# A change to a kernel

A Trainium2 kernel in raw Bass. Each change is traced through the code before it is run; then its result is given, and at the end why.

## The inputs

From the reference program:

~~~python
D_MODEL = 1024
BATCH = 1
SEQ = 512
DEPTH = 2
HEAD_DIM = 64
Q_BLOCK = 128
ROPE_THETA = 10000.0
NORM_EPS = 1e-6
A_HEADS = 4
A_V_DIM = 2 * HEAD_DIM
B_HEADS = 8
B_PATTERNS = ((128, 1), (512, 4), (2048, 16))
C_HEADS = 4
C_NOPE_DIM = 64
C_ROPE_DIM = 32
C_V_DIM = 128
C_Q_RANK = 384
C_KV_RANK = 256
D_HEADS = 4
D_HEAD_DIM = 128
MIX_WIDTH = A_HEADS * A_V_DIM + B_HEADS * HEAD_DIM
EVEN_WIDTHS = (A_HEADS * 2 * HEAD_DIM, A_HEADS * 2 * HEAD_DIM, A_HEADS * A_V_DIM,
               B_HEADS * HEAD_DIM, B_HEADS * HEAD_DIM, B_HEADS * HEAD_DIM)
ODD_WIDTHS = (C_Q_RANK, C_KV_RANK, C_ROPE_DIM,
              D_HEADS * D_HEAD_DIM, D_HEADS * D_HEAD_DIM, D_HEADS * D_HEAD_DIM)
EVEN_IN = 3072
ODD_IN = 2208
D_FF = 2816
CONV_WIDTH = 3
N_EVEN = (DEPTH + 1) // 2
N_ODD = DEPTH // 2
kernel_name = "hybrid_diff_dilated_mla_stickbreak_trunk"
_drawn_inputs = setup_inputs
def setup_inputs(seed: int = 0) -> dict:
    key = jax.random.key(seed)
    ks = iter(jax.random.split(key, 32))
    def dense(shape, fan_in):
        return jax.random.normal(next(ks), shape, jnp.float32) * (fan_in ** -0.5)
    def gain(shape):
        return 1.0 + 0.02 * jax.random.normal(next(ks), shape, jnp.float32)
    def small(shape, std):
        return std * jax.random.normal(next(ks), shape, jnp.float32)
    return {
        "x": jax.random.normal(next(ks), (BATCH, SEQ, D_MODEL), jnp.float32),
        "mix_norm_g": gain((DEPTH, D_MODEL)),
        "ffn_norm_g": gain((DEPTH, D_MODEL)),
        "final_norm_g": gain((D_MODEL,)),
        "ab_w_in": dense((N_EVEN, D_MODEL, EVEN_IN), D_MODEL),
        "a_lambda_q1": small((N_EVEN, HEAD_DIM), 0.1),
        "a_lambda_k1": small((N_EVEN, HEAD_DIM), 0.1),
        "a_lambda_q2": small((N_EVEN, HEAD_DIM), 0.1),
        "a_lambda_k2": small((N_EVEN, HEAD_DIM), 0.1),
        "a_subln_g": gain((N_EVEN, A_V_DIM)),
        "ab_w_out": dense((N_EVEN, MIX_WIDTH, D_MODEL), MIX_WIDTH),
        "cd_w_in": dense((N_ODD, D_MODEL, ODD_IN), D_MODEL),
        "c_q_norm_g": gain((N_ODD, C_Q_RANK)),
        "c_w_uq": dense((N_ODD, C_Q_RANK, C_HEADS * (C_NOPE_DIM + C_ROPE_DIM)), C_Q_RANK),
        "c_kv_norm_g": gain((N_ODD, C_KV_RANK)),
        "c_w_ukv": dense((N_ODD, C_KV_RANK, C_HEADS * (C_NOPE_DIM + C_V_DIM)), C_KV_RANK),
        "cd_w_out": dense((N_ODD, MIX_WIDTH, D_MODEL), MIX_WIDTH),
        "ffn_w_up": dense((DEPTH, D_MODEL, 2 * D_FF), D_MODEL),
        "ffn_conv_w": dense((DEPTH, CONV_WIDTH, D_FF), CONV_WIDTH),
        "ffn_conv_b": small((DEPTH, D_FF), 0.01),
        "ffn_w_down": dense((DEPTH, D_FF, D_MODEL), D_FF),
    }
def setup_inputs(seed=0):
    import zlib
    import numpy as np
    out = dict(_drawn_inputs(seed))
    spreads = {}
    factors = {'ffn_norm_g': 2.963,
     'final_norm_g': 2.995,
     'a_lambda_q1': 8.0,
     'a_subln_g': 4.072,
     'c_q_norm_g': 8.0,
     'c_kv_norm_g': 8.0,
     'ffn_conv_b': 8.0}
    for name, (base, spread) in spreads.items():
        noise = np.random.default_rng([zlib.crc32(name.encode()), seed]).standard_normal(out[name].shape)
        drawn = base * np.exp(spread * noise) if base else spread * noise
        out[name] = __import__('jax').numpy.asarray(drawn.astype(out[name].dtype))
    for name, factor in factors.items():
        out[name] = (out[name] * factor).astype(out[name].dtype)
    return out
~~~

## The kernel

This version passes the check below. Parts that the changes do not touch are left out, as marked.

~~~python
import math
from contextlib import ExitStack
import concourse.bass as bass
from concourse import mybir
SEQ, DM, DFF = 512, 1024, 2816
NT = SEQ // 128
KT = DM // 128
FT = DFF // 128
UNIT = 2048
LO_COLS = 512
IN_COLS = 4 * 384
EPS = 1e-6
LAM_INIT = 0.8 - 0.6 * math.exp(-0.3 * 0)
W_IN0 = 0
W_OUT0 = W_IN0 + 16
W_UP0 = W_OUT0 + 4
# ... lines 17 to 20 left out
W_C = W_D23 + 2
W_UQ = W_C + 3
W_UKV = W_UQ + 1
W_OUT1 = W_UKV + 1
W_UP1 = W_OUT1 + 4
W_DN1 = W_UP1 + FT
W_ALL = W_DN1 + FT // 2
# ... lines 28 to 30 left out
def trunk_program(nc, x_in, weights, consts, masks, vectors, gains, out):
# ... lines 32 to 34 left out
    n_tiles = W_ALL
    with ExitStack() as ctx:
        def sb(name, shape, dt=f32):
            return ctx.enter_context(nc.sbuf_tensor(name, shape, dt))
        def sem(name):
            return ctx.enter_context(nc.semaphore(name))
# ... lines 41 to 43 left out
        w_raw = sb("w_raw", [128, 2, UNIT])
        w_hi = sb("w_hi", [128, 2, UNIT], f32r)
        w_lo = sb("w_lo", [128, 2, UNIT], f32r)
# ... lines 47 to 87 left out
        rstd_in = sb("rstd_in", [128, 4])
# ... lines 89 to 105 left out
        ps = ctx.enter_context(nc.psum_tensor("ps", [128, 8, 512], f32))
        x_loaded = [sem(f"x_loaded{t}") for t in range(NT)]
        ident_loaded, cst_loaded, vec_loaded, mask_loaded = sem("ident_loaded"), sem("cst_loaded"), sem("vec_loaded"), sem("mask_loaded")
        gain_loaded, out_stored = sem("gain_loaded"), sem("out_stored")
        w_loaded = [sem("w_loaded0"), sem("w_loaded1")]
# ... lines 111 to 117 stand in the diff
        src_ready = sem("src_ready")
        turned, turn_hi, turn_lo = sem("turned"), sem("turn_hi"), sem("turn_lo")
        part_low, part_sum = sem("part_low"), sem("part_sum")
        head_high, head_low = sem("head_high"), sem("head_low")
        rope_ready, qk_turned, qT_ready, kT_ready = sem("rope_ready"), sem("qk_turned"), sem("qT_ready"), sem("kT_ready")
        scores_ready, max_ready, exp_ready, mult_ready = sem("scores_ready"), sem("max_ready"), sem("exp_ready"), sem("mult_ready")
        pT_ready, pT_copied, pv_ready, o_ready = sem("pT_ready"), sem("pT_copied"), sem("pv_ready"), sem("o_ready")
        mix_ready = sem("mix_ready")
        conv_started, conv_done, silu_ready = [[sem(f"{n}{l}") for l in range(2)] for n in
                                               ("conv_started", "conv_done", "silu_ready")]
        val_bank_free = [sem(f"val_bank_free{l}") for l in range(2)]
        act_hi, act_lo = [[sem(f"{n}{l}") for l in range(2)] for n in ("act_hi", "act_lo")]
        half_turned, half_hi, half_lo, early_added = sem("half_turned"), sem("half_hi"), sem("half_lo"), sem("early_added")
        d_k, latent_sum, dv_copied, c_copied, c_squared, c_turned, c_hi, c_lo, q_scaled, kv_scaled, c_roped = (
            sem(n) for n in ("d_k", "latent_sum", "dv_copied", "c_copied", "c_squared", "c_turned", "c_hi", "c_lo",
                             "q_scaled", "kv_scaled", "c_roped"))
        d_q, d_scores, d_soft, d_sp, d_arg, d_exp, d_turned, d_copied, d_pv, d_out = (
            sem(n) for n in ("d_q", "d_scores", "d_soft", "d_sp", "d_arg", "d_exp", "d_turned", "d_copied", "d_pv", "d_out"))
        front_added, front_squared, front_scaled, rstd_ready = (
            sem(n) for n in ("front_added", "front_squared", "front_scaled", "rstd_ready"))
        act_own, dve_own, pool_own = sem("act_own"), sem("dve_own"), sem("pool_own")
# ... lines 139 to 163 left out
        FIRST_BANK = (6, 7, 2, 3)
# ... lines 165 to 190 left out
        def _(sp):
            def load(m, slot, used=UNIT):
                sp.dma_start(w_raw[:, slot, 0:used], weights[m, :, 0:used]).then_inc(w_loaded[slot], 16)
            sp.dma_start(cst[:, 0:C_CMUL], consts[:, 0:C_CMUL]).then_inc(ident_loaded, 16)
            sp.dma_start(w_raw[:, 0, 0:768], weights[0, :, 0:768]).then_inc(first_loaded, 16)
            sp.dma_start(w_raw[:, 0, 768:IN_COLS], weights[0, :, 768:IN_COLS]).then_inc(w_loaded[0], 16)
            load_x(sp, 1)
            load_x(sp, 2)
            load(1, 1, IN_COLS)
# ... lines 200 to 203 left out
            with sp.Fori(1, n_tiles // 2) as j:
                for slot in range(2):
                    sp.wait_ge(w_lo_ready, 2 * j + slot - 1)
                    sp.dma_start(w_raw[:, slot, :].unsqueeze(1),
                                 weights[ds(2 * j + slot, 1), :, :].rearrange("m p n -> p m n"))\
                      .then_inc(w_loaded[slot], 16)
            if n_tiles % 2:
                sp.wait_ge(w_lo_ready, n_tiles - 2)
                load(n_tiles - 1, (n_tiles - 1) % 2)
# ... lines 213 to 218 left out
        def _(pool):
            own = Own(pool, pool_own)
            def split_lo(m, slot, used=UNIT, step=LO_COLS):
                pool.wait_ge(w_hi_ready, m + 1)
                for c in range(0, used, step):
                    cols = slice(c, c + step)
                    ins = pool.tensor_tensor(w_lo[:, slot, cols], w_raw[:, slot, cols],
                                             w_hi[:, slot, cols].bitcast(f32), ALU.subtract)
                ins.then_inc(w_lo_ready, 1)
            def split_range(a, b):
                b = min(b, n_tiles)
                if a >= b:
                    return
                if a % 2:
                    split_lo(a, 1)
                    a += 1
                if b - a >= 2:
                    with pool.Fori(0, (b - a) // 2) as j:
                        for slot in range(2):
                            split_lo(2 * j + (a + slot), slot)
                if (b - a) % 2:
                    split_lo(b - 1, 0)
            def rope_tile(g, t):
                pool.wait_ge(part_sum, 4 * g + (t + 1))
                src = y[:, t, ds(384 * g, 256)].rearrange("p (m d) -> p m d", m=4)
                t1, t2 = (tmp[:, j, 256 * (t % 2):256 * (t % 2) + 256].rearrange("p (m d) -> p m d", m=4) for j in range(2))
                cos, sin = (tab[:, t, :].unsqueeze(1).broadcast_to([128, 4, 64]) for tab in (cos64, sin64))
                own.mark(pool.tensor_tensor(t1, src, cos, ALU.mult))
                own.mark(pool.tensor_tensor(t2[:, :, 0:32], src[:, :, 32:64], sin[:, :, 0:32], ALU.mult))
                own.link(pool.tensor_tensor(t2[:, :, 32:64], src[:, :, 0:32], sin[:, :, 32:64], ALU.mult))
                q_dst, k_dst = stage_q(t), stage_k(t)
                pool.tensor_tensor(q_dst, t1[:, 0:2, :], t2[:, 0:2, :], ALU.add).then_inc(rope_ready, 1)
                k1, k2 = (tt[:, 2:4, :].unsqueeze(2).broadcast_to([128, 2, 2, 64]) for tt in (t1, t2))
                pool.tensor_tensor(k_dst, k1, k2, ALU.add).then_inc(rope_ready, 1)
            pool.wait_ge(cst_loaded, 16)
            for t in range(2):
                rope_tile(0, t)
            pool.tensor_copy(ident_bf[:, :], ident).then_inc(masks_ready, 1)
            pool.wait_ge(mask_loaded, 16)
            pool.tensor_copy(mask_bf[:, :], masks_f32).then_inc(masks_ready, 1)
            with pool.Fori(1, 8) as g:
                end = own.loop(g - 1, 7, 12)
                pool.wait_ge(qk_turned, 3 * g)
                for t in range(NT):
# ... lines 263 to 270 stand in the diff
            pool.wait_ge(c_copied, 8)
            kr4 = kr.unsqueeze(2)
# ... lines 273 to 281 left out
            for t in range(NT):
# ... lines 283 to 286 left out
                own.mark(pool.tensor_tensor(t1, q4, c4, ALU.mult))
                own.mark(pool.tensor_tensor(t2[:, :, 0:16], q4[:, :, 16:], s4[:, :, 0:16], ALU.mult))
# ... lines 289 to 295 stand in the diff
            def split_hi(slot, fill, used=UNIT):
                sc.wait_ge(w_loaded[slot], 16 * fill)
                sc.activation(w_hi[:, slot, 0:used], w_raw[:, slot, 0:used], ACT.Copy).then_inc(w_hi_ready, 1)
            def split_piece(m, a, b, last):
                sc.wait_ge(w_loaded[m % 2], 16 * (m // 2 + 1))
                ins = sc.activation(w_hi[:, m % 2, a:b], w_raw[:, m % 2, a:b], ACT.Copy)
                if last:
                    ins.then_inc(w_hi_ready, 1)
            def split_after(n):
                if n + 2 < n_tiles:
                    sc.wait_ge(mm_done, 4 * (n + 1))
                    split_hi(n % 2, n // 2 + 2)
            def split_after_in_loop(i, n0):
                sc.wait_ge(mm_done, 8 * i + 4 * (n0 + 1))
                split_hi(n0 % 2, i + (n0 // 2 + 2))
# ... lines 311 to 320 left out
            def inverse_root(a, b):
# ... lines 322 to 324 left out
                sc.activation(sd[:, a:b], sd[:, a:b], ACT.Exp, scale=-0.5).then_inc(sd_ready, 1)
# ... lines 326 to 335 left out
            def turn_tile(t):
                for g in range(2):
                    b = 2 * t + g
                    sc.wait_ge(turned, 8 * turns[0] + b + 1)
                    sc.activation(hT_hi[:, 4 * g:4 * g + 4, t * 128:(t + 1) * 128],
                                  ps[:, b, :].rearrange("p (j n) -> p j n", j=4), ACT.Copy).then_inc(turn_hi, 1)
# ... lines 342 to 345 left out
            def norm(k, n):
# ... lines 347 to 351 left out
                split_hi(n % 2, n // 2 + 2)
# ... lines 353 to 359 left out
                split_hi((n + 1) % 2, (n + 1) // 2 + 2)
# ... lines 361 to 363 left out
            def half_high(count, bank, place, t):
                sc.wait_ge(half_turned, count)
                sc.activation(hT_hi[:, place:place + 4, t * 128:(t + 1) * 128],
                              ps[:, bank, :].rearrange("p (j n) -> p j n", j=4), ACT.Copy).then_inc(half_hi, 1)
            def late_half(l):
                n0, place = (W_OUT1, 0) if l else (W_OUT0, 4)
                for t in range(NT):
                    if t == 3:
                        sc.wait_ge(mm_done, 4 * (n0 + 2))
                        split_hi((n0 + 1) % 2, (n0 + 1) // 2 + 2)
                    half_high(8 * l + 5 + t, t, place, t)
            def head_highs(g, between=None):
                for m in range(2):
                    if m and between:
                        between()
                    rows = slice(64 * m, 64 * m + 64)
                    sc.wait_ge(qk_turned, 3 * g + 2 * m + 1)
                    sc.activation(q_split[rows, m, :], ps[rows, 2, :], ACT.Copy, scale=0.125).then_inc(head_high, 1)
                    sc.wait_ge(qk_turned, 3 * g + 2 + m)
                    sc.activation(k_high[:, m, :], ps[:, m, :], ACT.Copy).then_inc(head_high, 1)
            def copy_low(g, u, bank):
                sc.wait_ge(mm_done, 8 * g + (u + 1))
                sc.activation(y[:, u, ds(384 * g, 384)], ps[:, bank, 0:384], ACT.Copy, scale=rstd_in[:, u:u + 1])\
# ... lines 387 to 405 left out
            def copy_pair(g, i):
# ... lines 407 to 410 left out
                sc.activation(probsT[:, i % 2, 0:w], ps[:, MIX_BANK[i], 0:w], ACT.Copy).then_inc(pT_copied, 2)
            def attention_a(g):
# ... lines 413 to 417 left out
                split_hi(0, g + 3, IN_COLS)
# ... lines 419 to 429 left out
                split_hi(1, g + 3, IN_COLS)
                copy_low(g + 2, 1, 5)
                head_highs(g + 1, lambda: copy_pair(g, 3))
            def copy_turned(g, k):
# ... lines 434 to 437 left out
                sc.activation(probsT[:, m, 0:w], ps[:, 2 + m, 0:w], ACT.Copy).then_inc(pT_copied, 1)
            def attention_b(g, more):
# ... lines 440 to 463 stand in the diff
                        if k in (7, 8):
                            copy_low(g + 2, k - 7, k - 3)
                if more:
                    head_highs(g + 1)
                if more == "last":
                    sc.wait_ge(mm_done, 8 * g + 16)
                    split_hi(1, g + 3, UNIT)
            def attention_c(h, g):
                for s in range(2):
                    sc.wait_ge(qk_turned, 24 + 4 * (g - 8) + 2 * s + 1)
                    sc.activation(qk[0:96, s, :], ps[0:96, 4 + 2 * s, :], ACT.Copy, scale=96 ** -0.5)\
                      .then_inc(qT_ready, 1)
                for k in range(9):
                    if k < 8:
                        exp_unit("C", g, k)
                    if EARLY_FILL[g].get(k - 1) == 3:
                        split_after(W_OUT1)
                    if k >= 1:
                        copy_turned(g, k - 1)
            def mlp(l, n0):
                n1 = n0 + FT
                def pair(i, before_last_split=None):
                    for s in range(2):
                        sc.wait_ge(mm_done, 8 * i + 4 * n0 + 2 * s + 2)
                        col = V_CONV + l * FT * 4 + 4 * s
                        sc.activation(qk[:, s, :], ps[:, s, :], ACT.Identity,
                                      scale=vec[:, ds(8 * i + (col + 2), 1)],
# ... lines 491 to 499 left out
                def first_highs():
                    sc.wait_ge(val_bank_free[l], 2 + 4)
                    for u in (0, 2):
                        sc.activation(first_hi[:, u:u + 2, :], act[:, u:u + 2, :], ACT.Copy).then_inc(act_hi[l], 2)
# ... lines 504 to 507 left out
                def halves(u0, kt, slot, count=4):
                    sc.activation(hT_hi[:, 4 * slot + u0:4 * slot + u0 + count, :], act[:, ds(kt, count), :], ACT.Copy)\
# ... lines 510 to 512 left out
                for j in range(4):
                    sc.wait_ge(mm_done, 4 * (n1 + j + 1))
                    split_hi(j % 2, (n1 + j) // 2 + 2)
# ... lines 516 to 520 left out
                with sc.Fori(0, 2) as i:
                    for b in range(2):
                        sc.wait_ge(mm_done, 8 * i + 4 * (n1 + b + 5))
                        split_hi(b, i + ((n1 + 4) // 2 + 2))
                        halves(0, 8 * i + (2 + 4 * b), b)
                sc.wait_ge(mm_done, 4 * (n1 + 9))
                split_hi(0, (n1 + 8) // 2 + 2)
# ... lines 528 to 530 left out
            def gained_high(b):
                t, g = b // 2, b % 2
                sc.wait_ge(turned, b + 1)
                for j in range(4):
                    ins = sc.activation(hT_hi[:, 4 * g + j, t * 128:(t + 1) * 128],
                                        ps[:, FIRST_TURN[t] + g, 128 * j:128 * j + 128], ACT.Copy,
                                        scale=cst[:, C_GAIN + 4 * g + j:C_GAIN + 4 * g + j + 1])
# ... lines 538 to 547 left out
            sc.activation(w_hi[:, 0, 768:IN_COLS], w_raw[:, 0, 768:IN_COLS], ACT.Copy).then_inc(w_hi_ready, 1)
# ... lines 549 to 561 left out
            sc.preload_act_table_set("natural_log_exp_and_others")
            sc.wait_ge(mm_done, 1)
            split_hi(0, 2, IN_COLS)
# ... lines 565 to 573 stand in the diff
            with sc.Fori(0, 4) as g:
                attention_a(g)
            for g, more in ((4, "first"), (5, "next"), (6, "last"), (7, "")):
                attention_b(g, more)
            sc.preload_act_table_set("sqrt_and_others")
            late_half(0)
            norm(1, W_OUT0 + 2)
# ... lines 581 to 586 left out
            def d_query(h):
                sc.wait_ge(mm_done, 4 * ((W_DQK, W_DQK + 1, W_D23, W_D23 + 1)[h]) + 2)
                sc.activation(qk[:, h, :], ps[:, (0, 2, 4, 4)[h], :], ACT.Copy, scale=128 ** -0.5).then_inc(d_q, 1)
# ... lines 590 to 602 left out
            def turned_high(c):
                sc.wait_ge(c_turned, c + 1)
                sc.activation(hT_hi[:, c, :], ps[:, C_BANK[c], :], ACT.Copy, scale=vec[:, V_CG + c:V_CG + c + 1])\
                  .then_inc(c_hi, 1)
            for n in range(17):
                if n < 16:
# ... lines 609 to 613 left out
                    own.link(sc.activation(tmp[:, m, 0:w], tmp[:, m, 0:w], ACT.Exp, scale=-1.0))
# ... lines 615 to 618 left out
                    if n >= 3:
                        sc.wait_ge(d_turned, n - 2)
                    sc.activation(probs[:, m, 0:w], d_sums[:, m, 0:w], ACT.Exp).then_inc(d_exp, 1)
# ... lines 622 to 634 stand in the diff
                        square_latent(c_fill(what)[0])
                if n == 11:
                    sc.wait_ge(mm_done, 4 * (W_C + 1))
                    split_piece(W_C + 2, 0, 1440, True)
                if n == 13:
                    inverse_root(0, 4)
                if n == 15:
                    sc.wait_ge(mm_done, 4 * (W_C + 2))
                    split_piece(W_UQ, 0, 1152, True)
# ... lines 644 to 647 left out
            split_piece(W_UKV, 0, 1536, True)
# ... lines 649 to 652 left out
            for t in range(NT):
                half_high(8 + t + 1, O_BANK[t], 4, t)
# ... lines 655 to 659 left out
            norm(3, W_OUT1 + 2)
# ... lines 661 to 669 left out
            for t in range(NT):
# ... lines 671 to 679 left out
                sc.activation(final[:, t, 0:512], final[:, t, 0:512], ACT.Copy, scale=rstd[:, t:t + 1])\
                  .then_inc(front_scaled, 1)
        @block.vector
        def _(ve):
# ... lines 684 to 687 left out
            def variance(a, b, scale, last=True):
                ins = ve.tensor_scalar(var[:, a:b], ss[:, a:b], scale, EPS, ALU.mult, ALU.add)
                if last:
# ... lines 691 to 694 left out
            def rsqrt(a, b, out=rstd):
                ve.wait_ge(sd_ready, roots[0])
                cols = slice(a, b)
# ... lines 698 to 701 left out
            def refine(a, b):
                ve.wait_ge(sd_ready, roots[0])
                cols = slice(a, b)
                own.link(ve.tensor_tensor(rs_a[:, cols], sd[:, cols], sd[:, cols], ALU.mult))
                own.link(ve.scalar_tensor_tensor(rs_a[:, cols], rs_a[:, cols], -0.5, var[:, cols], ALU.mult, ALU.mult))
                own.link(ve.scalar_tensor_tensor(rstd[:, cols], rs_a[:, cols], 1.5, sd[:, cols], ALU.add, ALU.mult))
            def split_lo(m, slot, used=UNIT):
# ... lines 709 to 714 stand in the diff
                hi = hT_hi[:, 4 * g:4 * g + 4, t * 128:(t + 1) * 128]
                ve.tensor_tensor(hT_lo[:, 4 * g:4 * g + 4, t * 128:(t + 1) * 128],
                                 ps[:, b, :].rearrange("p (j n) -> p j n", j=4), hi.bitcast(f32),
                                 ALU.subtract).then_inc(turn_lo, 1)
            def add_to_x(n, t):
                ve.wait_ge(mm_done, 4 * n + X_STEPS[t])
                part = x[:, t, 512:1024]
                ve.tensor_tensor(part, part, ps[:, 4 + t, :], ALU.add).then_inc(x_done, 1)
# ... lines 723 to 760 left out
            def head_lows(g):
                for m in range(2):
                    rows, other = slice(64 * m, 64 * m + 64), slice(64 - 64 * m, 128 - 64 * m)
                    ve.wait_ge(head_high, 4 * g + 2 * m + 1)
                    ve.scalar_tensor_tensor(q_split[other, m, :], ps[rows, 2, :], 0.125, q_split[rows, m, :].bitcast(f32),
                                            ALU.mult, ALU.subtract).then_inc(head_low, 1)
                    ve.wait_ge(head_high, 4 * g + 2 * m + 2)
# ... lines 768 to 774 stand in the diff
                ve.wait_ge(mm_done, 8 * g + (u + 1))
                ve.wait_ge(part_low, 4 * (g - 1) + (u - 3))
                dst = y[:, u - 4, ds(384 * g, 384)]
                ve.scalar_tensor_tensor(dst, ps[:, 4 + u % 2, 0:384], rstd_in[:, u - 4:u - 3], dst, ALU.mult, ALU.add)\
                  .then_inc(part_sum, 1)
            def half_low(count, bank, place, t):
                ve.wait_ge(half_hi, count)
                hi = hT_hi[:, place:place + 4, t * 128:(t + 1) * 128]
                ve.tensor_tensor(hT_lo[:, place:place + 4, t * 128:(t + 1) * 128],
                                 ps[:, bank, :].rearrange("p (j n) -> p j n", j=4), hi.bitcast(f32),
                                 ALU.subtract).then_inc(half_lo, 1)
# ... lines 786 to 790 left out
            def late_half(l):
                for t in range(NT):
                    if t == 3:
                        add_early(W_OUT1 if l else W_OUT0, 7)
                    half_low(8 * l + 5 + t, t, 0 if l else 4, t)
# ... lines 796 to 835 left out
            def attention_a(g):
# ... lines 837 to 840 left out
                split_lo(2 * g + 4, 0, IN_COLS)
# ... lines 842 to 854 left out
                split_lo(2 * g + 5, 1, IN_COLS)
# ... lines 856 to 859 left out
            def attention_b(g, more, between={}):
                for k in range(9):
                    if more and k in PART_ADD:
# ... lines 863 to 871 stand in the diff
                        heads_out("B", g, g, (k - 4) // 2)
                    if not more and k in OUT_ADD:
# ... lines 874 to 883 stand in the diff
                    add_early(W_OUT0, 0)
                if more:
# ... lines 886 to 888 left out
            def attention_c(h, g):
                for s in range(2):
                    ve.wait_ge(qk_turned, 24 + 4 * (g - 8) + 2 * s + 2)
                    ve.tensor_copy(qk[0:96, 2 + s, :], ps[0:96, 5 + 2 * s, :]).then_inc(kT_ready, 1)
                    if s == 0:
                        add_early(W_OUT1, 4 * (g - 8), 2)
                for k in range(11):
# ... lines 896 to 900 left out
                    if f is not None:
                        add_early(W_OUT1, f)
            def late_first(n, t):
                ve.wait_ge(mm_done, 4 * n + (1, 2, 3, 6)[t])
                part = x[:, t, 0:512]
                ve.tensor_tensor(part, part, ps[:, t, :], ALU.add)
            def mlp(l, n0):
                ve.sem_inc(val_bank_free[l], 2)
# ... lines 909 to 925 left out
                def first_lows():
                    for u in (0, 2):
                        ve.wait_ge(act_hi[l], u + 2)
                        ve.tensor_tensor(first_lo[:, u:u + 2, :], act[:, u:u + 2, :], first_hi[:, u:u + 2, :].bitcast(f32),
                                         ALU.subtract).then_inc(act_lo[l], 2)
# ... lines 931 to 935 left out
                def lows_of(done, u0, kt, slot, count=4):
                    ve.wait_ge(act_hi[l], done)
                    places = slice(4 * slot + u0, 4 * slot + u0 + count)
                    ve.tensor_tensor(hT_lo[:, places, :], act[:, ds(kt, count), :], hT_hi[:, places, :].bitcast(f32),
                                     ALU.subtract).then_inc(act_lo[l], count)
# ... lines 941 to 947 left out
                for t in range(NT):
                    part = x[:, t, 0:512]
                    ins = ve.tensor_tensor(part, part, ps[:, t, :], ALU.add)
# ... lines 951 to 956 left out
            ve.memset(ones[:, :], 1.0).then_inc(ones_ready, 1)
            def gained_low(b):
                t, g = b // 2, b % 2
                ve.wait_ge(turn_hi, b + 1)
                for j in range(4):
                    hi = hT_hi[:, 4 * g + j, t * 128:(t + 1) * 128]
                    ins = ve.scalar_tensor_tensor(hT_lo[:, 4 * g + j, t * 128:(t + 1) * 128],
                                                  ps[:, FIRST_TURN[t] + g, 128 * j:128 * j + 128],
                                                  cst[:, C_GAIN + 4 * g + j:C_GAIN + 4 * g + j + 1],
                                                  hi.bitcast(f32), ALU.mult, ALU.subtract)
                ins.then_inc(turn_lo, 1)
            def first_part_low(cols, made):
                ve.tensor_tensor(w_lo[:, 0, cols], w_raw[:, 0, cols], w_hi[:, 0, cols].bitcast(f32),
                                 ALU.subtract).then_inc(made, 1)
            ve.wait_ge(first_loaded, 16)
            ve.tensor_copy(w_hi[:, 0, 0:768], w_raw[:, 0, 0:768]).then_inc(first_high, 1)
            ve.wait_ge(first_high, 1)
            first_part_low(slice(0, 768), first_low)
            ve.wait_ge(ident_loaded, 16)
            gained_low(0)
            ve.wait_ge(w_hi_ready, 1)
            first_part_low(slice(768, IN_COLS), w_lo_ready)
# ... lines 979 to 981 left out
            ve.tensor_copy(w_hi[:, 1, 0:IN_COLS], w_raw[:, 1, 0:IN_COLS]).then_inc(w_hi_ready, 1)
            gained_low(4)
            gained_low(5)
            split_lo(1, 1, IN_COLS)
# ... lines 986 to 996 left out
            rsqrt(0, 4, rstd_in)
            ve.sem_inc(scale_ready, 1)
            copy_whole(0)
            copy_whole(1)
# ... lines 1001 to 1008 stand in the diff
                own.mark(ve.tensor_tensor(t1, src, cos, ALU.mult))
                own.mark(ve.tensor_tensor(t2[:, :, 0:32], src[:, :, 32:64], sin[:, :, 0:32], ALU.mult))
# ... lines 1011 to 1016 left out
            split_lo(3, 1, IN_COLS)
# ... lines 1018 to 1021 left out
            own.link(ve.tensor_tensor(neg_lam[:, :], lam_s[:, 3:4], lam_s[:, 2:3], ALU.subtract))
# ... lines 1023 to 1033 left out
            def sub_norms(first, steps):
                return {k: lambda n=first + j: sub_norm(n // 4, n % 4) for j, k in enumerate(steps)}
            between = {4: {3: lambda: refine(0, 16), **sub_norms(0, range(4, 9))}, 5: sub_norms(5, range(9)),
                       6: sub_norms(14, range(2))}
            for g, more in ((4, "first"), (5, "next"), (6, "last"), (7, "")):
                attention_b(g, more, between.get(g, {}))
            late_half(0)
            norm(1, W_OUT0 + 2)
# ... lines 1042 to 1065 left out
            def turned_low(c):
                ve.wait_ge(c_hi, c + 1)
                ve.scalar_tensor_tensor(hT_lo[:, c, :], ps[:, C_BANK[c], :], vec[:, V_CG + c:V_CG + c + 1],
                                        hT_hi[:, c, :].bitcast(f32), ALU.mult, ALU.subtract).then_inc(c_lo, 1)
            for n in range(16):
# ... lines 1071 to 1076 left out
                ve.tensor_tensor(sp_, ps[:, m, 0:w], sp_, ALU.subtract).then_inc(d_arg, 1)
# ... lines 1078 to 1100 left out
            for t in range(NT):
                ve.wait_ge(mm_done, 4 * (W_C + 2) + 2 * t + 2)
# ... lines 1103 to 1106 left out
            for t in range(NT):
                ve.wait_ge(mm_done, 4 * W_UKV + t + 1)
                kv = ps[:, UKV_BANK[t]:UKV_BANK[t] + 2, 0:384].rearrange("p c (h d) -> p c h d", h=2)
                ve.tensor_scalar(k_tok[:, t, :].rearrange("p (c h d) -> p c h d", c=2, h=2)[:, :, :, 0:64],
# ... lines 1111 to 1116 stand in the diff
                attention_c(g - 8, g)
            late_half(1)
            norm(3, W_OUT1 + 2)
# ... lines 1120 to 1129 left out
            for t in range(NT):
# ... lines 1131 to 1133 left out
                at = slice(t, t + 1)
# ... lines 1135 to 1147 left out
        def _(pe):
            PASSES = ((hT_hi, w_hi), (hT_hi, w_lo), (hT_lo, w_hi))
# ... lines 1150 to 1170 left out
            def last_two(n, a_part, b_part, b_ready=None, a_bank=4, a_ready=None):
                for step in ("A0", "A1", "A2", "B0", "B1", "A3", "x0", "B2", "x1", "B3"):
# ... lines 1173 to 1177 left out
                    k0, first = a_part if step[0] == "A" else b_part
                    if a_ready and step[0] == "A":
                        a_ready(t)
                    slot = (n + (step[0] == "B")) % 2
                    if step == "A0":
                        pe.wait_ge(w_lo_ready, n + 1)
                    if step == "B0":
                        pe.wait_ge(w_hi_ready, n + 2)
# ... lines 1186 to 1188 left out
                    for k, m in products:
                        if step == "B0" and (k, m) == (0, 1):
                            pe.wait_ge(w_lo_ready, n + 2)
                        h, w = PASSES[m]
                        bank = t + (4 if step[0] == "B" else a_bank)
                        ins = pe.matmul(ps[:, bank, :], h[:, k0 + k, t * 128:(t + 1) * 128],
                                        w[:, slot, k * 512:(k + 1) * 512], start=first and (k, m) == products[0],
# ... lines 1196 to 1199 left out
            def first_tile(tile):
                slot = tile % 2
                pe.wait_ge(w_hi_ready, tile + 1)
                for half, s in ((0, 0), (0, 1), (1, 0), (1, 1)):
# ... lines 1204 to 1211 left out
                    for k, m in products:
                        if half == 0 and s == 0 and (k, m) == (0, 1):
                            pe.wait_ge(w_lo_ready, tile + 1)
# ... lines 1215 to 1219 left out
                        ins = pe.matmul(ps[:, s, 256 * half:256 * half + 256],
                                        w[:, slot, k * 256 + 128 * s:k * 256 + 128 * s + 128],
# ... lines 1222 to 1225 left out
                    elif s == 0:
# ... lines 1227 to 1229 left out
            def tokens_tile(slot, first, last, k0, nk, width, banks, before=None, offset=0, inc=1):
                for t in range(NT):
                    if before:
                        before(t)
                    for k in range(nk):
                        for n, (h, w) in enumerate(PASSES):
                            ins = pe.matmul(ps[:, banks[t], 0:width], h[:, k0 + k, t * 128:(t + 1) * 128],
                                            w[:, slot, k * width:(k + 1) * width],
                                            start=first and k == 0 and n == 0,
                                            stop=last and k == nk - 1 and n == 2)
                    ins.then_inc(mm_done, inc)
            def channels(slot, s, bank, pitch=256):
                for k in range(KT):
                    for n, (h, w) in enumerate(PASSES):
                        ins = pe.matmul(bank, w[:, slot, k * pitch + 128 * s:k * pitch + 128 * s + 128], h[:, k:k + 1, :],
# ... lines 1245 to 1256 left out
                    ins = pe.transpose(ps[:, bank, 128 * j:128 * j + 128], source(t, j), ident)
                ins.then_inc(half_turned, 1)
            def early_turn(l, t):
                if l == 0:
                    pe.wait_ge(src_ready, t + 1)
                    if t < 2:
                        pe.wait_ge(part_sum, 4 * 7 + t + 3)
                    else:
                        pe.wait_ge(half_lo, t - 1)
                    turn_half(half_source(0, True), t, 4 + t % 2)
                else:
                    pe.wait_ge(kv_scaled, (1, 1, 3, 3)[t])
                    turn_half(half_source(1, True), t, O_BANK[t])
            def early_product(l, n0, place, f, bank=None):
                c, t = f // 4, f % 4
                if t == 0:
                    pe.wait_ge(w_lo_ready, n0 + c + 1)
# ... lines 1274 to 1285 left out
            def project_late(l):
                n0, place, last_group = (W_OUT1, 0, 9) if l else (W_OUT0, 4, 7)
# ... lines 1288 to 1302 left out
            def part_product(g, u, bank, passes, first, last):
                half, t = u // 4, u % 4
                for k in range(4):
                    for n in passes:
                        h_, w_ = PASSES[n]
                        ins = pe.matmul(ps[:, bank, 0:384], h_[:, 4 * half + k, t * 128:(t + 1) * 128],
                                        w_[:, half, k * 384:(k + 1) * 384], start=first and k == 0 and n == passes[0],
                                        stop=last and k == 3 and n == passes[-1])
                if last:
                    ins.then_inc(mm_done, 1)
            def part(g, u):
                if u % 4 == 0:
                    pe.wait_ge(w_lo_ready, 2 * g + (u // 4 + 1))
                if u < 2:
                    pe.wait_ge(part_sum, 4 * (g - 1) + (u + 3))
                elif u < 6:
                    pe.wait_ge(part_low, 4 * (g - 1) + (u - 1))
                else:
                    pe.wait_ge(part_sum, 4 * g + (u - 5))
                part_product(g, u, 4 + u % 2, (0, 1, 2), True, True)
            def turn_probs(kind, g, k):
                i, m, w = unit(k)
                if kind == "B":
                    pe.wait_ge(mult_ready, 8 * (g - 4) + k + 1)
# ... lines 1327 to 1376 left out
            def attention_a(g):
                scores("A", g, 0)
                part(g + 1, 3)
                scores("A", g, 1)
                part(g + 1, 4)
                scores("A", g, 2)
                part(g + 1, 5)
                turn_pair(g, 0)
                scores("A", g, 3)
                part(g + 1, 6)
                pair_values(g, 0)
                scores("A", g, 4)
                part(g + 1, 7)
                turn_pair(g, 1)
                scores("A", g, 5)
                part(g + 2, 0)
# ... lines 1393 to 1396 left out
                part(g + 2, 1)
# ... lines 1398 to 1401 left out
                part(g + 2, 2)
                pair_values(g, 3)
            def attention_b(g, more):
                for k in range(10):
                    if k < 8:
                        scores("B", g, k)
                    if k == 9 and more:
                        turn_qk(g + 1)
                    if more and k in NEXT_PART:
                        part(g + 1, NEXT_PART[k])
                    if more == "last":
# ... lines 1413 to 1415 left out
                    elif more and k in PART_AFTER:
                        part(g + 2, PART_AFTER[k])
                    if not more and k in OUT_FILL:
                        early_product(0, W_OUT0, 0, OUT_FILL[k])
                    if 1 <= k <= 8:
                        turn_probs("B", g, k - 1)
                    if more == "last" and k >= 8:
                        early_product(0, W_OUT0, 0, k - 8)
# ... lines 1424 to 1437 left out
            def attention_c(h, g):
                for k in range(10):
                    f = EARLY_FILL[g].get(k)
                    if k == 1:
                        early_product(1, W_OUT1, 4, f)
                    if k < 8:
# ... lines 1444 to 1448 left out
                        elif g == 8:
# ... lines 1450 to 1456 left out
                    if f is not None and k > 1:
                        early_product(1, W_OUT1, 4, f)
# ... lines 1459 to 1462 left out
                if g == 8:
                    early_product(1, W_OUT1, 4, 4, 2)
                    turn_heads(9, 1)
            def mlp(l, n0):
                def pair(i, first=False):
                    for half in range(2):
                        if first and half == 0:
                            first_tile(n0)
                            continue
                        pe.wait_ge(w_lo_ready, 2 * i + (n0 + half + 1))
# ... lines 1473 to 1477 left out
                pair(0, first=True)
# ... lines 1479 to 1481 left out
                def down_tile(slot, parts, last, wait_w, wait_lo, beside=False):
                    pe.wait_ge(w_lo_ready, wait_w)
                    pe.wait_ge(act_lo[l], wait_lo)
                    for c, units, first, stop, incs in parts:
                        for t in range(NT):
                            if beside and t == 2:
                                pe.wait_ge(val_bank_free[l], 2 + FT)
                            for u in units:
                                for n, (h, w) in enumerate(PASSES):
                                    if beside:
                                        a = first_lo[:, u, :] if n == 2 else first_hi[:, u, :]
                                    else:
                                        a = h[:, 4 * slot + u, :]
# ... lines 1495 to 1541 left out
            pe.wait_ge(w_hi_ready, 1)
# ... lines 1543 to 1545 left out
            pe.wait_ge(w_lo_ready, 1)
# ... lines 1547 to 1554 left out
            pe.wait_ge(w_hi_ready, 2)
            pe.wait_ge(w_lo_ready, 2)
# ... lines 1557 to 1560 left out
            pe.wait_ge(w_hi_ready, 3)
            for u, bank in ((0, 4), (1, 5)):
                part_product(1, u, bank, (0, 2), True, False)
            pe.wait_ge(w_lo_ready, 3)
# ... lines 1565 to 1568 left out
            pe.wait_ge(masks_ready, 2)
# ... lines 1570 to 1576 left out
            pe.wait_ge(w_lo_ready, W_DQK + 2)
            for s in range(2):
                channels((W_DQK + 1) % 2, s, ps[:, 2 + s:3 + s, :])
            for half in range(2):
                pe.wait_ge(w_lo_ready, W_DV + half + 1)
                tokens_tile((W_DV + half) % 2, half == 0, half == 1, 4 * half, 4, 512, range(4, 8))
            def d_project(a, b):
                for step in range(a, b):
                    block, k = step // 8, step % 8
                    tile = W_D23 + block // 2
                    if k == 0:
                        if block % 2 == 0:
                            pe.wait_ge(w_lo_ready, tile + 1)
# ... lines 1590 to 1596 left out
            def latent(what, parts):
# ... lines 1598 to 1600 left out
                for part in parts:
                    if t == 0:
                        pe.wait_ge(w_lo_ready, n + part + 1)
# ... lines 1604 to 1613 left out
                    ins.then_inc((mm_done, latent_sum)[part], 1)
# ... lines 1615 to 1623 left out
            def up_q(t):
# ... lines 1625 to 1629 left out
                for m, (h, w) in enumerate(PASSES):
                    if t == 0 and m == 1:
                        pe.wait_ge(w_lo_ready, W_UQ + 1)
# ... lines 1633 to 1639 left out
            def up_kv(t):
                if t == 0:
                    pe.wait_ge(w_lo_ready, W_UKV + 1)
# ... lines 1643 to 1810 left out
~~~

## The check

Each version is built for the chip and then run in the instruction-level simulator with its race detector on. The run must end, and the outputs must be finite and agree with the reference within bounds. A version can fail by a data race, a semaphore race, a deadlock, NaN or inf, wrong values, a read of memory that it has not written, or a refusal by the build. The simulator fills memory that was never written with NaN and refuses most reads of bytes that still belong to an earlier tile. The race detector takes semaphore waits and drains, with what follows from them, as order. Queue order serves between TensorE's matmuls and transposes, except in the row-tile case below; on another engine it does not order a compute instruction's write after an earlier compute instruction's read, whatever the distance. It also counts as data races, when nothing orders them, two engines on one PSUM bank and 32-partition quadrant, reads included; two matmuls from different row tiles of one tiling mode into one bank and quadrant; and two Pool instructions in which different Q7 cores both read or both write the same 16 partitions, the cores being counted from each operand's start partition. A wait on an engine's compute instruction covers its earlier compute instructions. Most reads of SBUF or PSUM bytes last written under another tensor's name are refused, padding included.

## Change 1, to the kernel above

~~~diff
--- before.py
+++ after.py
@@ -111,7 +111,7 @@
         w_hi_ready, w_lo_ready, mm_done = sem("w_hi_ready"), sem("w_lo_ready"), sem("mm_done")
         first_loaded, warm_ready = sem("first_loaded"), sem("warm_ready")
         first_high, first_low, scale_ready = sem("first_high"), sem("first_low"), sem("scale_ready")
-        masks_ready, ones_ready = sem("masks_ready"), sem("ones_ready")
+        masks_ready, ones_ready, out_low, whole_copied = sem("masks_ready"), sem("ones_ready"), sem("out_low"), sem("whole_copied")
         lam_dots, lam_exps = sem("lam_dots"), sem("lam_exps")
         x_done = sem("x_done")
         ss_ready, var_ready, sd_ready = sem("ss_ready"), sem("var_ready"), sem("sd_ready")
@@ -263,8 +263,8 @@
                     pool.wait_ge(rope_ready, 8 * g + 2 * t - 2)
                     rope_tile(g, t)
                 end()
-            pool.wait_ge(w_lo_ready, W_OUT0 + 2)
-            split_range(W_OUT0 + 2, W_C + 2)
+            pool.wait_ge(w_lo_ready, W_OUT0 + 1)
+            split_range(W_OUT0 + 1, W_C + 2)
             split_lo(W_C + 2, (W_C + 2) % 2, 1440, 480)
             split_lo(W_UQ, W_UQ % 2, 1152, 384)
             split_lo(W_UKV, W_UKV % 2, 1536)
@@ -289,7 +289,10 @@
                 own.link(pool.tensor_tensor(t2[:, :, 16:], q4[:, :, 0:16], s4[:, :, 16:], ALU.mult))
                 ins = pool.tensor_tensor(q4, t1, t2, ALU.add)
             ins.then_inc(c_roped, 1)
-            split_range(W_OUT1, n_tiles)
+            pool.wait_ge(out_low, 3)
+            pool.tensor_tensor(w_lo[:, W_OUT1 % 2, 1536:UNIT], w_raw[:, W_OUT1 % 2, 1536:UNIT],
+                               w_hi[:, W_OUT1 % 2, 1536:UNIT].bitcast(f32), ALU.subtract).then_inc(w_lo_ready, 1)
+            split_range(W_OUT1 + 1, n_tiles)
         @block.scalar
         def _(sc):
             own = Own(sc, act_own)
@@ -440,24 +443,27 @@
                 for k in range(9):
                     if k == 0 and more:
                         copy_low(g + 1, 2, 4)
+                    if more == "last" and k in (6, 7):
+                        half_high(2 * k - 11, 4, 0, 2 * k - 12)
                     if k < 8:
                         exp_unit("B", g, k)
+                    if more == "last" and k in (6, 7):
+                        half_high(2 * k - 10, 5, 0, 2 * k - 11)
                     if k >= 1:
                         copy_turned(g, k - 1)
                     if k == 1 and more:
                         copy_low(g + 1, 3, 5)
                     if k == 1 and more == "first":
                         inverse_root(0, 16)
-                    if k == 2 and more:
+                    if more == "last" and k in (1, 2):
                         sc.wait_ge(mm_done, 8 * g + 12)
-                        split_hi(0, g + 3, UNIT if more == "last" else IN_COLS)
+                        split_piece(2 * g + 4, 1024 * (k - 1), 1024 * k, k == 2)
+                    elif more and k == 2:
+                        sc.wait_ge(mm_done, 8 * g + 12)
+                        split_hi(0, g + 3, IN_COLS)
                     if k == 4 and not more:
                         split_after(W_OUT0)
-                    if more == "last":
-                        if k in (6, 7):
-                            half_high(2 * k - 11, 4, 0, 2 * k - 12)
-                            half_high(2 * k - 10, 5, 0, 2 * k - 11)
-                    elif more:
+                    if more and more != "last":
                         if k == 6:
                             sc.wait_ge(mm_done, 8 * g + 16)
                             split_hi(1, g + 3, IN_COLS)
@@ -565,9 +571,12 @@
             load_gain()
             sc.wait_ge(lam_dots, 1)
             sc.activation(lam_s[:, 2:4], lam_s[:, 0:2], ACT.Exp).then_inc(lam_exps, 1)
-            sc.wait_ge(mm_done, 8)
+            sc.wait_ge(scale_ready, 1)
+            for t in (2, 3):
+                sc.wait_ge(mm_done, 2 * t + 2)
+                sc.activation(y[:, t, 0:384], ps[:, FIRST_BANK[t], 0:384], ACT.Copy, scale=rstd_in[:, t:t + 1])\
+                  .then_inc(whole_copied, 1)
             split_hi(1, 2, IN_COLS)
-            sc.wait_ge(scale_ready, 1)
             copy_low(1, 0, 4)
             copy_low(1, 1, 5)
             head_highs(0)
@@ -622,13 +631,13 @@
                 if n in (0, 4):
                     sc.wait_ge(mm_done, 4 * (W_DV + 2 + n // 4))
                     split_piece(W_D23 + 1 + n // 4, 0, 1024, False)
-                if n in (1, 5):
+                if n in (1, 4):
                     split_piece(W_D23 + 1 + n // 4, 1024, UNIT, True)
                 if n == 2:
                     d_query(2)
                 if n == 5:
                     d_query(3)
-                if n == 7:
+                if n == 6:
                     split_after(W_D23 + 1)
                 if n < 16:
                     for what in latents_ending(n - 1):
@@ -709,6 +718,12 @@
                 ve.wait_ge(w_hi_ready, m + 1)
                 ve.tensor_tensor(w_lo[:, slot, 0:used], w_raw[:, slot, 0:used], w_hi[:, slot, 0:used].bitcast(f32),
                                  ALU.subtract).then_inc(w_lo_ready, 1)
+            def split_part(m, slot, a, b, last):
+                ve.wait_ge(w_hi_ready, m + 1)
+                ins = ve.tensor_tensor(w_lo[:, slot, a:b], w_raw[:, slot, a:b], w_hi[:, slot, a:b].bitcast(f32),
+                                       ALU.subtract)
+                if last:
+                    ins.then_inc(w_lo_ready, 1)
             def lows(b):
                 t, g = b // 2, b % 2
                 ve.wait_ge(turn_hi, 8 * turns[0] + b + 1)
@@ -768,7 +783,7 @@
                     ve.tensor_tensor(k_low[:, m, :], ps[:, m, :], k_high[:, m, :].bitcast(f32), ALU.subtract)\
                       .then_inc(head_low, 1)
             def copy_whole(t):
-                ve.wait_ge(mm_done, (2, 4, 6, 8)[t])
+                ve.wait_ge(mm_done, (2, 4)[t])
                 ve.tensor_scalar(y[:, t, 0:384], ps[:, FIRST_BANK[t], 0:384], rstd_in[:, t:t + 1], None, ALU.mult)\
                   .then_inc(part_sum, 1)
             def add_part(g, u):
@@ -863,9 +878,8 @@
                         add_part(g + 1, PART_ADD[k])
                     if 1 <= k < 8:
                         max_unit(g, k)
-                    if more == "last" and k >= 7:
-                        half_low(2 * k - 13, 4, 0, 2 * k - 14)
-                        half_low(2 * k - 12, 5, 0, 2 * k - 13)
+                    if more == "last" and k in (6, 7):
+                        half_low(2 * k - 11, 4, 0, 2 * k - 12)
                     if k == 8 and more and more != "last":
                         split_lo(2 * g + 5, 1, IN_COLS)
                     if k >= 4 and k % 2 == 0:
@@ -874,10 +888,12 @@
                         add_early(W_OUT0, OUT_ADD[k])
                     if k < 8:
                         weigh_unit(g, k)
-                    if k == 1 and not more:
-                        split_lo(W_OUT0 + 1, 1, UNIT)
-                    if k == 3 and more:
-                        split_lo(2 * g + 4, 0, UNIT if more == "last" else IN_COLS)
+                    if more == "last" and k in (6, 7):
+                        half_low(2 * k - 10, 5, 0, 2 * k - 11)
+                    if more == "last" and k in (2, 3):
+                        split_part(2 * g + 4, 0, 1024 * (k - 2), 1024 * (k - 1), k == 3)
+                    elif more and k == 3:
+                        split_lo(2 * g + 4, 0, IN_COLS)
                     if k in between:
                         between[k]()
                 if more == "last":
@@ -1001,8 +1017,8 @@
             split_lo(2, 0, IN_COLS)
             ve.wait_ge(cst_loaded, 16)
             def rope(t):
-                copy_whole(t)
-                ve.wait_ge(part_sum, t + 1)
+                ve.wait_ge(whole_copied, t - 1)
+                ve.sem_inc(part_sum, 1)
                 src = y[:, t, 0:256].rearrange("p (m d) -> p m d", m=4)
                 t1, t2 = (xn[:, t - 2, 256 * j:256 * j + 256].rearrange("p (m d) -> p m d", m=4) for j in range(2))
                 cos, sin = (tab[:, t, :].unsqueeze(1).broadcast_to([128, 4, 64]) for tab in (cos64, sin64))
@@ -1111,6 +1127,11 @@
                                  kv[:, :, :, 0:64], rstd[:, 4 + t:5 + t], None, ALU.mult)
                 ve.tensor_scalar(v_tok[:, t, :].rearrange("p (c h d) -> p c h d", c=2, h=2),
                                  kv[:, :, :, 64:192], rstd[:, 4 + t:5 + t], None, ALU.mult).then_inc(kv_scaled, 1)
+                if t < 3:
+                    ve.wait_ge(w_hi_ready, W_OUT1 + 1)
+                    part = slice(512 * t, 512 * t + 512)
+                    ve.tensor_tensor(w_lo[:, W_OUT1 % 2, part], w_raw[:, W_OUT1 % 2, part],
+                                     w_hi[:, W_OUT1 % 2, part].bitcast(f32), ALU.subtract).then_inc(out_low, 1)
             for t in range(NT):
                 half_low(8 + t + 1, O_BANK[t], 4, t)
             for g in (8, 9):
~~~

### Trace

1. Hunks in diff order.
- Semaphores `out_low` and `whole_copied` are added.
- Pool starts splitting at tile `W_OUT0 + 1`.
- Pool writes columns 1536:2048 of `w_lo` for `W_OUT1`, then splits from `W_OUT1 + 1`.
- Scalar `attention_b`: the `half_high` calls move around `exp_unit`, and tile 16 is split in two pieces at k = 1, 2.
- Scalar start: ACT copies banks `FIRST_BANK[2]`, `FIRST_BANK[3]` into `y`.
- Latent phase: a piece moves from n = 5 to 4, and `split_after(W_D23 + 1)` from 7 to 6.
- Vector: `split_part` is new; `copy_whole` keeps t = 0, 1; the `half_low` calls move to k = 6, 7; tile 16's low part is split at k = 2, 3; the tile 17 split is removed.
- `rope(t)` waits `whole_copied` and does `ve.sem_inc(part_sum, 1)`.
- The kv loop writes three 512-column parts of `w_lo` for `W_OUT1`.

2. Tile 17. W_OUT0 = 16. VectorE's `split_part(16, 0, ...)` increments at k == 3, making `w_lo_ready` 17. Pool waits 17, then `split_range(17, W_C + 2)` takes the odd branch, `split_lo(17, 1)`, which waits `w_hi_ready` 18. ACT supplies that after its g = 6 loop with `split_hi(1, g + 3, UNIT)`: fill 9, tile 17. That split waited `mm_done` 64, so the readers of tile 15 in slot 1 are finished. The 18th increment comes from an engine that waited for the 17th, so two engines cannot meet one wait here. `sp` loads tile 19 at `w_lo_ready` 18, after Pool's reads.

3. Can Pool reach that split in time? Its rope loop ends with g = 7, needing `qk_turned` 21 and `part_sum` up to 32, both fed by groups 6 and 7 before the W_OUT0 products. TensorE's fill with c = 1 waits `w_lo_ready` 18; ACT produced the high part before entering g = 7. No printed cycle.

4. Tile 16 in pieces. At k == 1, ACT has just run `copy_low(7, 3, 5)`, whose wait is `mm_done` 8·7 + 4 = 60; the new wait 8·6 + 12 is the same 60. The pieces are 0:1024 and 1024:2048, and only k == 2 increments `w_hi_ready`, to 17. `split_piece` waits `w_loaded[0]` 16·9, the same fill as before. VectorE waits 17 for both parts, at k = 2 and 3. At k = 2 ACT needs `turn_probs(1)`, hence `weigh_unit(1)`, which VectorE issued at k = 1; `max_unit` 2 also precedes the wait. No cycle in the printed order.

5. Half highs and lows. At k = 6 the calls are `half_high(1, 4, 0, 0)` and `(2, 5, 0, 1)`; at k = 7, counts 3 and 4 for tiles 2 and 3. The lows use the same counts 1 to 4. TensorE's `early_turn` for t = 2 waits `half_lo` 1, and t = 3 waits 2, so banks 4 and 5 are not overwritten under a reader. `half_low` waits `half_hi`, so ACT and VectorE do not share a bank.

6. Does the move lock? Suppose the early turns stand at TensorE k = 6, 7, before `turn_probs(k - 1)`. At k = 6, `scores` and turns 0 and 1 need nothing from ACT's exp 6. `half_high(1)` passes, then exp 6 (max 6 precedes `half_low(1)`), `half_high(2)` and `copy_turned(5)`. VectorE does `half_low(1)`, `heads_out`, `weigh_unit(6)`, `half_low(2)`. At k = 7, turns 2 and 3 find `half_lo` 1 and 2. With the turns at 7, 8, the same walk also runs. The exact places (lines 1413 to 1415) are left out. The turns for t = 0, 1 need `part_sum` 31 and 32, so `add_part(7, 7)` must stand in `PART_ADD` at k ≤ 6; that table is left out too. This is a residual deadlock risk.

7. First group. ACT waits `scale_ready`, then `mm_done` 6 and 8 for t = 2, 3, and copies banks 2 and 3 into `y[:, t, 0:384]` with the `[P,1]` scale `rstd_in`: a legal PSUM read and SBUF write. `split_hi(1, 2)` then follows `mm_done` 8, as its removed wait required. VectorE sends `scale_ready` before needing tile 3's high part, so nothing circles.

8. The `part_sum` increment. `copy_whole(0)` and `copy_whole(1)` increment on completion; `rope(2)` adds `ve.wait_ge(whole_copied, t - 1)` and `ve.sem_inc(part_sum, 1)`. Could the bare increment pass `copy_whole(1)` and satisfy Pool's `part_sum` 2 early? The Trainium skill's PSUM page says a sequencer-only increment waits for dispatch, not completion. Between the two stand `split_lo(2, 0, IN_COLS)` with its `w_hi_ready` wait, and the `cst_loaded` and `whole_copied` waits; none names the copies. On this text the order is weak. Against it, the check says a wait on an engine's compute instruction covers its earlier compute instructions; if the detector counts `sem_inc` so, values 1 and 2 still cover both copies. All increments stay on one queue. How the detector treats a bare increment is not printed, so C remains open.

9. Latent phase. At n = 4, `split_piece(W_D23 + 2, 0, 1024)` is followed by 1024:2048 of the same tile, since 4 // 4 = 1; its `mm_done` wait has just passed. At n = 6, `split_after(W_D23 + 1)` waits `mm_done` 4·(W_D23 + 2). `d_query(3)` at n = 5 already waits two counts lower. The schedule in which `d_project` supplies the last two is left out; a modest deadlock risk.

10. W_OUT1. VectorE waits `w_hi_ready` W_OUT1 + 1, writes 0:1536 in three parts and raises `out_low` to 3. Pool waits 3, writes 1536:2048 and increments `w_lo_ready` once. The low parts reuse a slot whose readers belong to W_UQ; VectorE is already past `mm_done` 4·W_UKV + 1, so they are done. ACT's line for the high part's split is left out, but it must precede the `early_product` of W_OUT1. `kv_scaled` is sent before each part, so the early turns for t = 0, 1 are not starved. The next load of that slot waits `w_lo_ready`, which covers VectorE's reads through `out_low`. `split_range(W_OUT1 + 1, n_tiles)` keeps slots by parity.

11. Weighing. Every traced tile count, bank and slot reuse closes. The riskiest access is Pool's read of `y` in `rope_tile(0, 1)`, held by `pool.wait_ge(part_sum, ...)` and the rule that a wait covers an engine's earlier instructions. Open risks are that bare increment (C) and unseen schedule places (D). A pass is the forecast, with moderate confidence.

Verdict before the run: it passes the check (chance of passing: 66 in 100).

### Result

The version failed with a semaphore race.

~~~text
SemaphoreRace: DVE (I-1755) increments semaphore 135:part_sum from 2 to 3 and is not ordered after Pool (I-111)'s wait for it >= 1, which can be met by DVE (I-1748) (incremented it to 1) and also by this update: on hardware the wait may pass after either.
~~~

## Trying a fix

Step 8 found it. DVE I-1755 is the bare `ve.sem_inc(part_sum, 1)` of `rope(2)`, 2 to 3; I-1748 is `copy_whole(0)`; Pool I-111 is `rope_tile(0, 0)`'s wait for 1. The increment must follow the completed copies, so each `rope(t)` needs a wait for `part_sum` t.

~~~diff
--- before.py
+++ after.py
@@ -1018,4 +1018,5 @@
             ve.wait_ge(cst_loaded, 16)
             def rope(t):
+                ve.wait_ge(part_sum, t)
                 ve.wait_ge(whole_copied, t - 1)
                 ve.sem_inc(part_sum, 1)
~~~

The wait for 2 orders the increment to 3 after both `copy_whole` increments, which are all that Pool's waits for 1 and 2 count; the wait for 3 orders the next one. VectorE has already issued what each wait needs, so no cycle arises and the counts stay. The remaining risk is a fault hidden behind this one, in the tile 17 handover, the early turns or the W_OUT1 parts, whose partners are partly left out. Chance of passing: 80 in 100.

The patched version passed the check.

The run confirms that the race is gone and that none hid behind it; the patched version was not run on a chip. The patch cures the fault. It gives up any start of `rope(t)` before the copies complete. "The increment must follow" is too strong: order after Pool's waits would also serve. "each `rope(t)` needs" it is also false: `rope(3)`'s bare increment already follows `rope(2)`'s wait.

## Why change 1 failed

The Trainium skill's PSUM page decides it: a sequencer-only increment waits for earlier engine instructions to be dispatched, not completed. Before the change, `copy_whole(2)` put this increment on a VectorE copy, behind the others in a strict FIFO. By that page's rule a chip would be exposed too; whether the bare increment would in fact overtake the copies there was not run.

The trace in hindsight. Step 8 held the fault and let it go. Against the dispatch rule it set "a wait on an engine's compute instruction covers its earlier compute instructions" and the shared queue. That rule concerns increments carried by engine instructions, and a bare increment is not one; queue position is the very thing the cited rule rejects. It also asked only about Pool's wait for 2, while the wait in `rope_tile(0, 0)` is for 1. Following `whole_copied` back to ACT's `scale_ready` and `mm_done` waits would have shown no link to Pool or to the copies' completion.

Step 11 called Pool's read of `y` in `rope_tile(0, 1)` held by its `part_sum` wait, which is false, because that count can include a bare increment. It ranked this beside unseen places and still forecast a pass. The deadlock doubts of steps 6 and 9 did not materialise: the patched version keeps those placements and passed.

To carry over. When a change puts a bare `sem_inc` on a semaphore that earlier engine instructions also increment, check for each wait that does not count the bare increment that this increment is ordered after the increments that the wait counts, or after the wait itself. If not, the bare one may land first and meet even the lowest wait.
